# A change to a kernel

A Trainium2 kernel in Tile. Each change is traced through the code before it is run; then its result is given, and at the end why.

## The inputs

From the reference program:

~~~python
D_MODEL = 1024
BATCH = 1
SEQ = 1024
DEPTH = 1
GRID_W = 64
CTX_LEN = 256
N_MOD = 6
MLSTM_HEADS = 4
MLSTM_DQK = 128
MLSTM_DV = 256
MLSTM_CHUNK = 64
CONV_K = 5
DIFF_HEADS = 8
DIFF_HEAD_DIM = 64
Q_BLOCK = 128
ROPE_BASE = 10000.0
ROPE_AXIS_DIM = DIFF_HEAD_DIM // 2
ROPE_FREQS = ROPE_AXIS_DIM // 2
FFN_HIDDEN = -(-8 * D_MODEL // (3 * 256)) * 256
M_QK_W = MLSTM_HEADS * MLSTM_DQK
M_V_W = MLSTM_HEADS * MLSTM_DV
M_GATES = 4 * MLSTM_HEADS
DA_W = DIFF_HEADS * 2 * DIFF_HEAD_DIM
IN_SIZES = (M_QK_W, M_QK_W, M_V_W, M_V_W, M_GATES, DA_W, DA_W, DA_W, D_MODEL, D_MODEL)
IN_WIDTH = sum(IN_SIZES)
IN_SPLIT_POINTS = tuple(int(s) for s in np.cumsum(IN_SIZES)[:-1])
kernel_name = 'hybrid_mlstm_diffattn_dit_block'
_drawn_inputs = setup_inputs
def setup_inputs(seed: int = 0) -> dict:
    key = jax.random.key(seed)
    ks = jax.random.split(key, 32)
    def nrm(k, shape, s):
        return jax.random.normal(k, shape, jnp.float32) * s
    fg_base = jnp.linspace(3.0, 6.0, MLSTM_HEADS, dtype=jnp.float32)[None, :]
    b_gate = jnp.concatenate([
        nrm(ks[9], (DEPTH, MLSTM_HEADS), 0.1),
        fg_base + nrm(ks[10], (DEPTH, MLSTM_HEADS), 0.1),
        nrm(ks[11], (DEPTH, MLSTM_HEADS), 0.1),
        fg_base + nrm(ks[12], (DEPTH, MLSTM_HEADS), 0.1)], axis=-1)
    return {
        'x': nrm(ks[0], (BATCH, SEQ, D_MODEL), 1.0),
        'c': nrm(ks[1], (BATCH, D_MODEL), 1.0),
        'ctx': nrm(ks[2], (BATCH, CTX_LEN, D_MODEL), 1.0),
        'c_ctx': nrm(ks[3], (D_MODEL,), 1.0),
        'w_mod': nrm(ks[4], (DEPTH, D_MODEL, N_MOD * D_MODEL), D_MODEL ** -0.5),
        'b_mod': nrm(ks[5], (DEPTH, N_MOD * D_MODEL), 0.02),
        'norm1': 1.0 + nrm(ks[6], (DEPTH, D_MODEL), 0.02),
        'norm2': 1.0 + nrm(ks[7], (DEPTH, D_MODEL), 0.02),
        'w_in': nrm(ks[8], (DEPTH, D_MODEL, IN_WIDTH), D_MODEL ** -0.5),
        'b_gate': b_gate,
        'conv_w': nrm(ks[13], (DEPTH, CONV_K, 2 * M_QK_W), CONV_K ** -0.5),
        'conv_b': nrm(ks[14], (DEPTH, 2 * M_QK_W), 0.02),
        'mlstm_norm': 1.0 + nrm(ks[15], (DEPTH, M_V_W), 0.02),
        'q_norm': 1.0 + nrm(ks[16], (DEPTH, DIFF_HEAD_DIM), 0.02),
        'k_norm': 1.0 + nrm(ks[17], (DEPTH, DIFF_HEAD_DIM), 0.02),
        'lam_vecs': nrm(ks[18], (DEPTH, 4, DIFF_HEAD_DIM), 0.1),
        'diff_norm': 1.0 + nrm(ks[19], (DEPTH, 2 * DIFF_HEAD_DIM), 0.02),
        'w_branch_a': nrm(ks[20], (DEPTH, M_V_W, D_MODEL), M_V_W ** -0.5),
        'w_branch_b': nrm(ks[21], (DEPTH, DA_W, D_MODEL), DA_W ** -0.5),
        'w_out': nrm(ks[22], (DEPTH, D_MODEL, D_MODEL), D_MODEL ** -0.5),
        'w_ffn_in': nrm(ks[23], (DEPTH, D_MODEL, 2 * FFN_HIDDEN), D_MODEL ** -0.5),
        'w_ffn_out': nrm(ks[24], (DEPTH, FFN_HIDDEN, D_MODEL), FFN_HIDDEN ** -0.5),
    }
def setup_inputs(seed=0):
    import zlib
    import numpy as np
    out = dict(_drawn_inputs(seed))
    spreads = {}
    factors = {'norm1': 8.0,
     'norm2': 11.518,
     'conv_b': 200.0,
     'mlstm_norm': 94.022,
     'q_norm': 8.0,
     'k_norm': 8.0,
     'diff_norm': 80.003}
    for name, (base, spread) in spreads.items():
        noise = np.random.default_rng([zlib.crc32(name.encode()), seed]).standard_normal(out[name].shape)
        drawn = base * np.exp(spread * noise) if base else spread * noise
        out[name] = jnp.asarray(drawn.astype(out[name].dtype))
    for name, factor in factors.items():
        out[name] = (out[name] * factor).astype(out[name].dtype)
    return out
~~~

## The kernel

This version passes the check below. Parts that the changes do not touch are left out, as marked.

~~~python
# ... lines 1 to 3 stand in the diff
import concourse.bass as bass
import concourse.tile as tile
from concourse import mybir
F32 = mybir.dt.float32
F32R = mybir.dt.float32r
AF = mybir.ActivationFunctionType
ALU = mybir.AluOpType
AX = mybir.AxisListType
PSUM = bass.MemoryType.PSUM
DRAM = bass.MemoryType.DRAM
P = 128
D = 1024
S = 1024
CT = 256
KK = D // P
NT = S // P
NCT = CT // P
TOK = S + CT
NCH = TOK // P
MH = 4
DK = 128
DV = 256
CONV = 5
AH = 8
HD = 64
KEYS = TOK
HID = 2816
NHID = HID // P
# ... lines 32 to 46 stand in the diff
        r = raw.tile([P, width], F32, name="wr", tag=f"wr{width}")
        nc.sync.dma_start(r, src)
        hi = wp.tile([P, width], F32R, name="wh", tag=f"wh{width}")
        lo = wp.tile([P, width], F32R, name="wl", tag=f"wl{width}")
        nc.gpsimd.tensor_scalar(out=hi, in0=r, scalar1=1.0, scalar2=1.0, op0=ALU.mult, op1=ALU.mult)
        nc.vector.tensor_tensor(out=lo, in0=r, in1=hi.bitcast(F32), op=ALU.subtract)
        return hi, lo
    def dump(self, name, ap, sl=None):
        if name in self.dbg:
            d = self.dbg[name]
            self.nc.sync.dma_start(d if sl is None else d[sl], ap)
    def constants(self, st):
        nc, a = self.nc, self.a
        c = self.cst = self.pool(st, "cst")
        self.ident = c.tile([P, P], F32, name="ident")
        nc.sync.dma_start(self.ident, a["k_ident"])
# ... lines 63 to 77 left out
    def mod_tile(self, wp, ps, t, pieces=4):
        nc = self.nc
        R = ps.tile([P, 512], F32, name="modR", tag="modR")
        w = wp.tile([P, KK, 512], F32, name="wm", tag="wm")
        for i in range(pieces):
            k = KK // pieces
            nc.sync.dma_start(w[:, i * k:(i + 1) * k, :], self.a["w_mod"][t][:, i * k:(i + 1) * k, :])
        for kk in range(KK):
            g = kk % 4
            nc.tensor.matmul(R[32 * g:32 * g + 32, :], self.cpad[:, kk, :], w[:, kk, :],
                             start=(kk < 4), stop=(kk >= 4), skip_group_check=True)
        rs = wp.tile([P, 512], F32, name="modRs", tag="modRs")
        nc.scalar.copy(rs, R)
        return rs
    def mod_columns(self, ps, rs, t):
        nc = self.nc
        pc = ps.tile([P, 4, 2], F32, name="modC", tag="modC")
        for m in range(4):
            nc.tensor.matmul(pc[:, m, :], rs[:, m * P:(m + 1) * P], self.sel, start=True, stop=True)
        nc.vector.tensor_tensor(out=self.mod[:, 4 * t:4 * t + 4, :], in0=pc,
                                in1=self.cols[:, 4 * t:4 * t + 4].unsqueeze(2).to_broadcast([P, 4, 2]), op=ALU.add)
    def rstd_of(self, pool, ssq, n, count, scale=1.0):
        nc = self.nc
        v = pool.tile([P, n], F32, name="rsv", tag=f"rsv{n}")
        nc.gpsimd.tensor_scalar(out=v, in0=ssq, scalar1=1.0 / count, scalar2=EPS, op0=ALU.mult, op1=ALU.add)
        r = pool.tile([P, n], F32, name="rsr", tag=f"rsr{n}")
        nc.gpsimd.tensor_tensor(out=r, in0=v, in1=self.phalf[:, :n], op=ALU.pow)
        return r
    def phase_norm1(self):
        nc, a = self.nc, self.a
        with ExitStack() as st:
            p = self.pool(st, "n1", side="right", bufs=2)
            raw = self.pool(st, "n1raw", side="right", bufs=1)
            ps = self.pool(st, "n1ps", space=PSUM, bufs=2)
            groups = [("c", 0, 2), ("x", 0, 4), ("x", 4, 4)]
            xr = []
            for gi, (src, t0, n) in enumerate(groups):
                for t in range(t0, t0 + n):
                    x = raw.tile([P, D], F32, name="xr", tag="xr", bufs=10)
# ... lines 117 to 125 stand in the diff
                xs = []
                for t in range(n):
                    x = xr[i]
                    i += 1
                    junk = p.tile([P, D], F32, name="junk", tag="junk")
                    ssq = p.tile([P, 1], F32, name="ssq", tag="ssq")
                    nc.scalar.activation(junk, x, AF.Square, accum_out=ssq)
                    r = self.rstd_of(p, ssq, 1, D)
                    nc.vector.tensor_scalar(out=x, in0=x, scalar1=r, scalar2=None, op0=ALU.mult)
                    xs.append(x)
                xt = raw.tile([P, KK, n * P], F32, name="xt", tag=f"xt{gi}")
                xts.append(xt)
                for kk in range(KK):
                    pt = ps.tile([P, n * P], F32, name="pt", tag="pt")
                    for t in range(n):
                        nc.tensor.transpose(pt[:, t * P:(t + 1) * P], xs[t][:, kk * P:(kk + 1) * P], self.ident)
                    nc.scalar.copy(xt[:, kk, :], pt)
            for r in range(2):
                nc.vector.scalar_tensor_tensor(out=self.gn[:, :, r], in0=self.mod[:, 8:16, r], scalar=1.0,
                                               in1=self.cols[:, 48:56], op0=ALU.add, op1=ALU.mult)
            for gi, (src, t0, n) in enumerate(groups):
                r = 1 if src == "c" else 0
                hi_t, lo_t = (self.CH, self.CL) if src == "c" else (self.XH, self.XL)
                for kk in range(KK):
                    xt = xts[gi][:, kk, :]
                    hi = hi_t[:, kk, t0 * P:(t0 + n) * P]
                    lo = lo_t[:, kk, t0 * P:(t0 + n) * P]
                    nc.vector.tensor_scalar(out=xt, in0=xt, scalar1=self.gn[:, kk, r:r + 1],
                                            scalar2=self.mod[:, kk, r:r + 1], op0=ALU.mult, op1=ALU.add)
                    nc.scalar.copy(hi, xt)
                    nc.vector.tensor_tensor(out=lo, in0=xt, in1=hi.bitcast(F32), op=ALU.subtract)
# ... lines 157 to 165 left out
    def xpairs(self, t0, n, ctx=False):
        h, l = (self.CH, self.CL) if ctx else (self.XH, self.XL)
        return [(h[:, kk, t0:t0 + n], l[:, kk, t0:t0 + n]) for kk in range(KK)]
    def gates(self, wpools, ps, rows_out):
        nc, a, tc = self.nc, self.a, self.tc
        AT, ET = self.AT, self.ET
        with ExitStack() as st:
            p = self.pool(st, "gt", side="left")
            wh, wl = self.split_w(wpools, "g", a["w_g"], 1024)
            whv, wlv = wh.rearrange("p (k m) -> p k m", k=KK), wl.rearrange("p (k m) -> p k m", k=KK)
# ... lines 176 to 203 left out
            av = ig.rearrange("p (c s) -> p c s", c=NCH)
# ... lines 205 to 245 left out
            for c in range(NCH):
                pt = ps.tile([P, P], F32, name="gpt", tag="tr")
# ... lines 248 to 252 left out
    def qk_conv(self, wpools, ps, work, h, which, out):
        nc, a = self.nc, self.a
        ci = which * MH + h
        wh, wl = self.split_w(wpools, "qk", a["w_qk"][h, which], 1024)
        whv, wlv = wh.rearrange("p (k m) -> p k m", k=KK), wl.rearrange("p (k m) -> p k m", k=KK)
        wpair = [(whv[:, kk, :], wlv[:, kk, :]) for kk in range(KK)]
        for T, ctx, dest in out:
# ... lines 260 to 275 left out
    def phase_mlstm(self, hA_d):
        nc, a = self.nc, self.a
        with ExitStack() as st:
# ... lines 279 to 290 left out
            raw = self.pool(st, "mraw", side="right", bufs=2)
# ... lines 292 to 295 left out
            qk = self.pool(st, "mqk", side="right", bufs=2)
# ... lines 297 to 305 left out
    def proj256(self, wpools, src):
        out = []
        for half in range(2):
            wh, wl = self.split_w(wpools, "v", src[half], 1024)
# ... lines 310 to 312 left out
    def mlstm_head(self, wpools, ps, wk, vp, j, h, qT, kT, rows, mn, maskd, hA_d):
# ... lines 314 to 317 left out
        order = [0, 1, 2, 9, 3, 8, 4, 7, 5, 6]
# ... lines 319 to 334 left out
        for s in range(NCH):
            for d in range(2):
# ... lines 337 to 369 left out
                if s < NCH - 1:
                    pk = ps.tile([P, P], F32, name="pk", tag="tr")
                    nc.tensor.transpose(pk, kT[:, tok], self.ident)
                    kw = j.tile([P, P], F32, name="kw", tag=f"kw{d}")
# ... lines 374 to 383 left out
    def mlstm_out(self, ps, wk, j, h, t, wo, hs, mn, hA_d):
        nc = self.nc
        po = ps.tile([P, DV], F32, name="po", tag="pj")
        self.mm3(po, self.xpairs(t * P, P), wo)
        so = j.tile([P, DV], F32, name="so", tag="so")
        nc.scalar.activation(so, po, AF.Tanh, scale=0.5)
        nc.vector.tensor_scalar(out=so, in0=so, scalar1=0.5, scalar2=0.5, op0=ALU.mult, op1=ALU.add)
        nc.vector.tensor_tensor(out=so, in0=so, in1=mn[:, h * DV:(h + 1) * DV], op=ALU.mult)
        jk = j.tile([P, DV], F32, name="jk", tag="jk")
        ssq = j.tile([P, 1], F32, name="ssqh", tag="ssqh")
        nc.scalar.activation(jk, hs[:, t, :], AF.Square, accum_out=ssq)
        r = self.rstd_of(j, ssq, 1, DV)
        nc.vector.scalar_tensor_tensor(out=so, in0=hs[:, t, :], scalar=r, in1=so, op0=ALU.mult, op1=ALU.mult)
        pt = ps.tile([P, 2, P], F32, name="pht", tag="tr")
        for m in range(2):
            nc.tensor.transpose(pt[:, m, :], so[:, m * P:(m + 1) * P], self.ident)
        stg = j.tile([P, 2, P], F32, name="stg", tag="stg")
        nc.scalar.copy(stg, pt)
        nc.sync.dma_start(hA_d[2 * h:2 * h + 2, :, t * P:(t + 1) * P].rearrange("m p s -> p m s"), stg)
    def phase_attn(self, hB_d):
        nc, a = self.nc, self.a
        with ExitStack() as st:
            c = self.pool(st, "ac", side="right")
            C2 = c.tile([P, NT, 2, HD], F32, name="C2")
            S2 = c.tile([P, NT, 2, HD], F32, name="S2")
            kg = c.tile([P, HD], F32, name="kg")
            dn = c.tile([P, 1], F32, name="dn")
            nlam = c.tile([P, 1], F32, name="nlam")
            nc.sync.dma_start(dn, a["diff_norm"])
            nc.vector.tensor_scalar(out=dn, in0=dn, scalar1=1.0 - LAM_INIT, scalar2=None, op0=ALU.mult)
            nc.sync.dma_start(kg, a["qkn"][1, 0].partition_broadcast(P))
            with ExitStack() as st2:
                t = self.pool(st2, "at", side="right")
                gq = t.tile([P, 2, 2, HD], F32, name="gq")
                nc.sync.dma_start(gq.rearrange("p a b f -> p (a b f)"),
                                  a["qkn"].rearrange("a b f -> (a b f)").partition_broadcast(P))
                cs = t.tile([P, NT, 2, HD], F32, name="cs")
                nc.sync.dma_start(cs, a["k_rope"])
                for w in range(2):
                    for (dst, ai) in ((C2, 0), (S2, 1)):
                        nc.gpsimd.tensor_tensor(out=dst[:, :, w, :], in0=cs[:, :, ai, :],
                                                in1=gq[:, w, ai, :].unsqueeze(1).to_broadcast([P, NT, HD]), op=ALU.mult)
                lv = t.tile([P, 4, HD], F32, name="lv")
                nc.sync.dma_start(lv.rearrange("p a f -> p (a f)"),
                                  a["lam_vecs"].rearrange("a f -> (a f)").partition_broadcast(P))
                pr = t.tile([P, 2, HD], F32, name="lpr")
                nc.vector.tensor_tensor(out=pr, in0=lv[:, 0:4:2, :], in1=lv[:, 1:4:2, :], op=ALU.mult)
                l2 = t.tile([P, 2], F32, name="l2")
                nc.vector.reduce_sum(l2, pr, axis=AX.X)
                nc.scalar.activation(l2, l2, AF.Exp)
# ... lines 434 to 467 stand in the diff
            wh, wl = self.split_w(wpools, "da", self.a["w_da"][h, i], 768)
            whv, wlv = wh.rearrange("p (k m) -> p k m", k=2), wl.rearrange("p (k m) -> p k m", k=2)
            w += [(whv[:, kk, :], wlv[:, kk, :]) for kk in range(2)]
        hd["w"] = w
    def attn_proj(self, ps, j, hd, t):
        nc = self.nc
        ctx = t >= NT
        n = 256 if ctx else 384
        o = 384 - n
        pp = ps.tile([P, 384], F32, name="pp", tag="pp")
        w = [(wh[:, o:384], wl[:, o:384]) for wh, wl in hd["w"]]
        self.mm3(pp[:, o:384], self.xpairs((t - NT if ctx else t) * P, P, ctx), w)
        V = hd["V"]
# ... lines 481 to 593 stand in the diff
            raw = self.pool(st, "graw", side="right", bufs=2)
            wp = self.pool(st, "gw", side="right", bufs=3)
            ps = self.pool(st, "gps", space=PSUM, bufs=4)
            j = self.pool(st, "gj", side="right", bufs=2)
            xst = self.xst
            def load_h(pool, src, key):
                out = []
                for kk in range(KK):
                    r = raw.tile([P, S], F32, name="hraw", tag="wr1024")
                    nc.sync.dma_start(r, src[kk])
                    hi = pool.tile([P, S], F32R, name="hh", tag=f"hh{kk}")
                    lo = pool.tile([P, S], F32R, name="hl", tag=f"hl{kk}")
                    nc.scalar.copy(hi, r)
                    nc.vector.tensor_tensor(out=lo, in0=r, in1=hi.bitcast(F32), op=ALU.subtract)
                    out.append((hi, lo))
# ... lines 609 to 614 left out
            def weights(src):
                wh, wl = self.split_w((raw, wp), "m", src, 1024)
                whv, wlv = wh.rearrange("p (k m) -> p k m", k=KK), wl.rearrange("p (k m) -> p k m", k=KK)
                return [(whv[:, kk, :], wlv[:, kk, :]) for kk in range(KK)]
            xm = [(self.XH[:, kk, :], self.XL[:, kk, :]) for kk in range(KK)]
            def sig(dst, p):
                nc.scalar.activation(dst, p, AF.Tanh, scale=0.5)
                nc.gpsimd.tensor_scalar(out=dst, in0=dst, scalar1=0.5, scalar2=0.5, op0=ALU.mult, op1=ALU.add)
            with ExitStack() as st2:
                hp = self.pool(st2, "hA", side="left")
# ... lines 625 to 636 left out
            sgp = self.pool(st, "gsg", side="right", bufs=1)
# ... lines 638 to 656 left out
    def phase_mod2(self):
        nc, a = self.nc, self.a
        with ExitStack() as st:
# ... lines 660 to 663 left out
            for gi, t in ((0, 4), (0, 5), (1, 10), (1, 11)):
                rs = self.mod_tile(p, ps, t)
# ... lines 666 to 673 left out
    def phase_out(self, y, x1, XH2, XL2):
        nc, a = self.nc, self.a
        with ExitStack() as st:
            raw = self.pool(st, "oraw", side="right", bufs=1)
# ... lines 678 to 683 left out
            for half in range(2):
                w = []
                for i in range(4):
                    wh, wl = self.split_w((raw, wp), "o", a["w_out"][half, i], 1024)
# ... lines 688 to 690 left out
                for t in range(NT):
# ... lines 692 to 697 left out
                    po = ps.tile([P, 512], F32, name="poo", tag="poo")
# ... lines 699 to 702 left out
                    if half == 1:
                        jk = j.tile([P, D], F32, name="n2s", tag="n2s", bufs=1)
# ... lines 705 to 708 left out
                        for k4 in range(2):
                            pt = ps.tile([P, 4, P], F32, name="pt2", tag="pt2")
                            xt = j.tile([P, 4, P], F32, name="xt2", tag="xt2")
                            for k in range(4):
                                kk = k4 * 4 + k
                                nc.tensor.transpose(pt[:, k, :], jk[:, kk * P:(kk + 1) * P], self.ident)
                            for k in range(4):
                                kk = k4 * 4 + k
                                nc.vector.tensor_scalar(out=xt[:, k, :], in0=pt[:, k, :], scalar1=self.gn[:, kk, 2:3],
                                                        scalar2=self.mod[:, 24 + kk, 0:1], op0=ALU.mult, op1=ALU.add)
                            hi = XH2[:, 4 * k4:4 * k4 + 4, ts]
# ... lines 720 to 722 left out
    def phase_ffn(self, x1, XH2, XL2, out):
        nc, a = self.nc, self.a
        parts = [4, 4, 4, 4, 3, 3]
        with ExitStack() as st:
            raw = self.pool(st, "fraw", side="right", bufs=2)
            wp = self.pool(st, "fw", side="right", bufs=3)
            wo = self.pool(st, "fwo", side="right", bufs=4)
            ps = self.pool(st, "fps", space=PSUM, bufs=2)
            j = self.pool(st, "fj", side="right", bufs=2)
            up = self.pool(st, "fu", side="right", bufs=4)
            gp = self.pool(st, "fg", side="right", bufs=1)
            g2 = gp.tile([P, D], F32, name="g2")
            nc.sync.dma_start(g2, self.g_d[1])
            xm = [(XH2[:, kk, :], XL2[:, kk, :]) for kk in range(KK)]
            h0 = 0
            for pi, np_ in enumerate(parts):
                us, ws = [], []
                for i in range(np_):
                    hid = h0 + i
                    wpair = []
                    for ab in range(2):
                        wh, wl = self.split_w((raw, wp), "fi", a["w_fi"][hid, ab], 1024)
                        whv, wlv = wh.rearrange("p (k m) -> p k m", k=KK), wl.rearrange("p (k m) -> p k m", k=KK)
                        wpair.append([(whv[:, kk, :], wlv[:, kk, :]) for kk in range(KK)])
# ... lines 747 to 749 left out
                    for t0 in (0, 512):
# ... lines 751 to 754 left out
                        sas.append(sa)
                    for ti, t0 in enumerate((0, 512)):
# ... lines 757 to 760 left out
                        nc.scalar.copy(uh[:, t0:t0 + 512], sa)
                        nc.vector.tensor_tensor(out=ul[:, t0:t0 + 512], in0=sa, in1=uh[:, t0:t0 + 512].bitcast(F32),
                                                op=ALU.subtract)
                    us.append((uh, ul))
                    ws.append(self.split_w((raw, wo), "fo", a["w_fo"][hid], 1024))
                for t in range(NT):
                    ts = slice(t * P, (t + 1) * P)
                    for half in range(2):
                        hs = slice(half * 512, half * 512 + 512)
                        po = ps.tile([P, 512], F32, name="pfo", tag="pfo")
                        self.mm3(po, [(u[:, ts], l[:, ts]) for u, l in us], [(h[:, hs], l[:, hs]) for h, l in ws])
                        gy = j.tile([P, 512], F32, name="fgy", tag="fgy")
                        nc.vector.tensor_tensor(out=gy, in0=po, in1=g2[:, hs], op=ALU.mult)
                        nc.gpsimd.tensor_tensor(out=x1[:, t, hs], in0=x1[:, t, hs], in1=gy, op=ALU.add)
                    if pi == len(parts) - 1:
                        nc.sync.dma_start(out[ts, :], x1[:, t, :])
                h0 += np_
# ... lines 778 to 783 stand in the diff
            hB_d = dr.tile([AH, P, S], F32, name="hB_d")
            self.g_d = dr.tile([2, P, D], F32, name="g_d")
            self.xst = ExitStack()
            xp = self.pool(self.xst, "xn", side="left")
            self.XH = xp.tile([P, KK, S], F32R, name="XH")
            self.XL = xp.tile([P, KK, S], F32R, name="XL")
            cst2 = ExitStack()
            cp = self.pool(cst2, "cn", side="left")
            self.CH = cp.tile([P, KK, CT], F32R, name="CH")
            self.CL = cp.tile([P, KK, CT], F32R, name="CL")
            self.phase_norm1()
            self.dump("xh", self.XH.bitcast(F32))
# ... lines 796 to 803 left out
            self.phase_attn(hB_d)
            if upto == "attn":
                self.copy_dram("hB", hB_d); cst2.close(); self.xst.close(); return
# ... lines 807 to 809 left out
            yp = self.pool(yst, "y", side="right")
            y = yp.tile([P, KK, S], F32, name="y")
            self.phase_merge(hA_d, hB_d, y)
            self.dump("yT", y)
            x1p = self.pool(st, "x1", side="left")
            x1 = x1p.tile([P, NT, D], F32, name="x1")
            x2p = self.pool(st, "xn2", side="left")
# ... lines 817 to 824 left out
def rope_constants():
    rows = S // 64
    row = np.repeat(np.arange(rows, dtype=np.float32), 64)
    col = np.tile(np.arange(64, dtype=np.float32), rows)
    inv = np.float32(10000.0) ** (-np.arange(16, dtype=np.float32) / np.float32(16))
    ang = np.concatenate([row[:, None] * inv, col[:, None] * inv], axis=-1).astype(np.float32)
    cos, sin = np.cos(ang).astype(np.float32), np.sin(ang).astype(np.float32)
    t = np.zeros((S, 2, HD), np.float32)
# ... lines 833 to 844 left out
def arrange(inputs):
    f = {k: np.asarray(v) for k, v in inputs.items()}
    w_in = f["w_in"][0]
    cuts = np.cumsum([512, 512, 1024, 1024, 16, 1024, 1024, 1024, 1024, 1024])
# ... lines 849 to 866 left out
    A["convw"] = np.concatenate([f["conv_w"][0].T.reshape(8, P, CONV), f["conv_b"][0].reshape(8, P, 1)],
                                axis=2).transpose(1, 0, 2)
# ... lines 869 to 894 left out
def kernel(**inputs):
# ... lines 896 to 899 left out
    aps = {}
    for n, v in arrays.items():
        aps[n] = nc.dram_tensor(n, v.shape, mybir.dt.from_np(v.dtype), kind="ExternalInput").ap()
    aps["out"] = nc.dram_tensor("out", (S, D), F32, kind="ExternalOutput").ap()
# ... lines 904 to 907 left out
~~~

## The check

Each version is built for the chip and then run in the instruction-level simulator with its race detector on. The run must end, and the outputs must be finite and agree with the reference within bounds. A version can fail by a data race, a semaphore race, a deadlock, NaN or inf, wrong values, a read of memory that it has not written, or a refusal by the build. The simulator fills memory that was never written with NaN and refuses most reads of bytes that still belong to an earlier tile. Tile gives a tile its slot at its first write; tiles of one tag take their slots in the order in which the code first writes them, while other ready work may be reordered; a deadlock over slots is found when the kernel is built. The race detector takes semaphore waits and drains, with what follows from them, as order. Queue order serves between TensorE's matmuls and transposes, except in the row-tile case below; on another engine it does not order a compute instruction's write after an earlier compute instruction's read, whatever the distance. It also counts as data races, when nothing orders them, two engines on one PSUM bank and 32-partition quadrant, reads included; two matmuls from different row tiles of one tiling mode into one bank and quadrant; and two Pool instructions in which different Q7 cores both read or both write the same 16 partitions, the cores being counted from each operand's start partition. A wait on an engine's compute instruction covers its earlier compute instructions. Most reads of SBUF or PSUM bytes last written under another tensor's name are refused, padding included.

## Change 1, to the kernel above

~~~diff
--- before.py
+++ after.py
@@ -1,3 +1,4 @@
+import heapq
 import math
 from contextlib import ExitStack
 import numpy as np
@@ -32,15 +33,192 @@
 EPS = 1e-6
 LAM_INIT = 0.8 - 0.6 * math.exp(-0.3 * 0)
 BIG = 1e30
+DEBUG = None
+class Engine:
+    def __init__(self, rec, name):
+        self._rec, self._name = rec, name
+    def __getattr__(self, func):
+        return lambda *args, **kw: self._rec.add(self._name, func, args, kw)
+class Recorder:
+    DELAY = {"tensor": 0.2, "scalar": 0.15, "vector": 0.17, "gpsimd": 0.15, "sync": 0.0}
+    SAME = {"tensor": 0.0, "scalar": 0.1, "vector": 0.127, "gpsimd": 0.09, "sync": 0.0}
+    def __init__(self, nc):
+        self.nc = nc
+        for e in self.DELAY:
+            setattr(self, e, Engine(self, e))
+        self.rank = 0.0
+        self.clear()
+    def clear(self):
+        self.ops, self.preds, self.hist = [], [], {}
+    @staticmethod
+    def region(ap):
+        dims = ap.ap
+        if ap.space == DRAM:
+            lo = ap.offset + sum(min(0, s * (n - 1)) for s, n in dims)
+            hi = ap.offset + sum(max(0, s * (n - 1)) for s, n in dims) + 1
+            return 0, 1, lo, hi
+        p0 = ap.start_partition()
+        row = dims[0][0]
+        off = ap.offset - p0 * row
+        lo = off + sum(min(0, s * (n - 1)) for s, n in dims[1:])
+        hi = off + sum(max(0, s * (n - 1)) for s, n in dims[1:]) + 1
+        if ap.space == PSUM:
+            return 0, P, 0, 4096
+        return p0, p0 + dims[0][1], lo, hi
+    def add(self, eng, func, args, kw):
+        aps = [v for v in args if isinstance(v, bass.AP)]
+        named = [k for k in kw if isinstance(kw[k], bass.AP)]
+        outs = []
+        if "out" in kw:
+            outs.append(kw["out"])
+        else:
+            outs.append(aps.pop(0))
+        if "accum_out" in kw:
+            outs.append(kw["accum_out"])
+        ins = aps + [kw[k] for k in named if k not in ("out", "accum_out")]
+        i = len(self.ops)
+        preds = set()
+        for wr, group in ((False, ins), (True, outs)):
+            for ap in group:
+                p0, p1, f0, f1 = self.region(ap)
+                h = self.hist.setdefault(ap.name, [])
+                keep = []
+                shared = ap.space == PSUM
+                for e in h:
+                    if e[0] < p1 and p0 < e[1] and e[2] < f1 and f0 < e[3]:
+                        other = shared and (e[5] == i or self.ops[e[5]][0] != eng)
+                        if (wr or e[4] or other) and e[5] != i:
+                            preds.add(e[5])
+                        if wr and p0 <= e[0] and e[1] <= p1 and f0 <= e[2] and e[3] <= f1:
+                            continue
+                    keep.append(e)
+                keep.append((p0, p1, f0, f1, wr, i))
+                self.hist[ap.name] = keep
+        self.ops.append((eng, func, args, kw, self.rank, self.cost(eng, func, outs, ins, kw)))
+        self.preds.append(preds)
+    @staticmethod
+    def cost(eng, func, outs, ins, kw):
+        n = 1
+        for s, c in outs[0].ap[1:]:
+            n *= c
+        n_in = 1
+        for s, c in ins[0].ap[1:] if ins else ():
+            n_in *= c
+        if eng == "tensor":
+            if func == "transpose":
+                return 0.109
+            if ins[0].dtype == F32R:
+                return n / 2400 * (1 if n >= 256 else 4) + 0.003
+            return max(n / 600 + 0.005, 0.22 if n >= P else 0.43)
+        if eng == "vector":
+            n = max(n, n_in)
+            wide = [a for a in ins if a.size() > P]
+            if func in ("reciprocal",):
+                return 0.065 + 0.00615 * n
+            fast = len(wide) <= 1 and all(a.space != PSUM for a in ins + outs) and func != "reduce_max" and func != "reduce_sum"
+            return 0.07 + (0.00052 if fast else 0.00104) * n + 0.06 * sum(a.size() == P for a in ins[1:])
+        if eng == "scalar":
+            return 0.05 + 0.00083 * n + (0.09 if "accum_out" in kw else 0.0) + 0.1 * sum(a.size() == P for a in ins[1:])
+        if eng == "gpsimd":
+            if func == "tensor_tensor":
+                return (0.1 + 0.002 * n) if kw["op"] != ALU.pow else 0.3 + 0.17 * n
+            return 0.1 + 0.00105 * n
+        return outs[0].nbytes() / 360e3
+    def order(self):
+        ops, preds = self.ops, self.preds
+        n = len(ops)
+        succ = [[] for _ in range(n)]
+        left = [len(p) for p in preds]
+        for i, p in enumerate(preds):
+            for q in p:
+                succ[q].append(i)
+        ready = [0.0] * n
+        free = {e: 0.0 for e in self.DELAY}
+        dma = 0.0
+        waiting = {e: [] for e in self.DELAY}
+        avail = {e: [] for e in self.DELAY}
+        for i in range(n):
+            if not left[i]:
+                heapq.heappush(waiting[ops[i][0]], (0.0, i))
+        out = []
+        while len(out) < n:
+            best = None
+            for e in free:
+                w, av = waiting[e], avail[e]
+                while w and w[0][0] <= free[e] + 0.02:
+                    r, i = heapq.heappop(w)
+                    heapq.heappush(av, (ops[i][4], i))
+                if av:
+                    t, i = free[e], av[0][1]
+                elif w:
+                    t, i = w[0]
+                else:
+                    continue
+                if best is None or t < best[0]:
+                    best = (t, e, i, bool(av))
+            t, e, i, from_av = best
+            heapq.heappop(avail[e] if from_av else waiting[e])
+            t = max(t, ready[i])
+            c = ops[i][5]
+            if e == "sync":
+                free[e] = t + 0.08
+                dma = max(dma, t + 0.6) + c
+                end = dma + 1.6
+            else:
+                end = free[e] = t + c
+            out.append((t, i))
+            for k in succ[i]:
+                d = self.SAME[e] if ops[k][0] == e else self.DELAY[e]
+                ready[k] = max(ready[k], end + d)
+                left[k] -= 1
+                if not left[k]:
+                    heapq.heappush(waiting[ops[k][0]], (ready[k], k))
+        self.span = max(free.values())
+        if DEBUG is not None:
+            DEBUG.append((self.span, [(t, ops[i][5], ops[i][0], ops[i][1], ops[i][2], ops[i][3], i) for t, i in out], preds))
+        return [i for _, i in out]
+    def flush(self):
+        for i in self.order():
+            eng, func, args, kw = self.ops[i][:4]
+            getattr(getattr(self.nc, eng), func)(*args, **kw)
+        self.clear()
+class Slots:
+    def __init__(self, pool, bufs, psum):
+        self.pool, self.bufs, self.psum = pool, bufs, psum
+        self.tags = {}
+    def tile(self, shape, dtype, name, tag=None, bufs=None):
+        tag = tag or name
+        n = 1
+        for d in shape[1:]:
+            n *= d
+        if tag not in self.tags:
+            size = -(-n // 512) * 512 if self.psum else n
+            self.tags[tag] = [[self.pool.tile([P, size], dtype, name=f"{name}{i}", tag=f"{tag}_{i}", bufs=1)
+                               for i in range(bufs or self.bufs)], 0, shape[0], n]
+        t = self.tags[tag]
+        buf = t[0][t[1] % len(t[0])]
+        t[1] += 1
+        v = buf[0:shape[0], 0:n]
+        if len(shape) == 2:
+            return v
+        names = "abcd"[:len(shape) - 1]
+        return v.rearrange("p (" + " ".join(names) + ") -> p " + " ".join(names),
+                           **{x: d for x, d in zip(names[1:], shape[2:])})
 class Net:
     def __init__(self, tc, a, dbg=None):
-        self.tc, self.nc, self.a = tc, tc.nc, a
+        self.tc, self.nc, self.a = tc, Recorder(tc.nc), a
         self.dbg = dbg or {}
     def pool(self, st, name, bufs=1, space=None, side=None):
-        kw = dict(name=name, bufs=bufs, side=side, reuse_waits="tile")
+        kw = dict(name=name, bufs=1, side=side)
+        if space != DRAM:
+            kw["reuse_waits"] = "tile"
         if space is not None:
             kw["space"] = space
-        return st.enter_context(self.tc.tile_pool(**kw))
+        p = st.enter_context(self.tc.tile_pool(**kw))
+        if space == DRAM:
+            return p
+        st.callback(self.nc.flush)
+        return Slots(p, bufs, space == PSUM)
     def split_w(self, pools, key, src, width):
         nc = self.nc
         raw, wp = pools
@@ -117,9 +295,8 @@
                     nc.sync.dma_start(x, a["ctx" if src == "c" else "x"][t * P:(t + 1) * P, :])
                     xr.append(x)
                 if gi == 0:
-                    mods = [self.mod_tile(p, ps, t) for t in (0, 1, 2, 3)]
-                    for t in range(4):
-                        self.mod_columns(ps, mods[t], t)
+                    for m in range(4):
+                        self.mod_columns(ps, self.mod_tile(p, ps, m), m)
             xts = []
             i = 0
             for gi, (src, t0, n) in enumerate(groups):
@@ -434,34 +611,73 @@
                 nc.vector.tensor_tensor(out=nlam, in0=l2[:, 1:2], in1=l2[:, 0:1], op=ALU.subtract)
                 nc.vector.tensor_scalar(out=nlam, in0=nlam, scalar1=-LAM_INIT, scalar2=None, op0=ALU.add)
             self.ac = dict(C2=C2, S2=S2, kg=kg, dn=dn, nlam=nlam)
-            raw = self.pool(st, "araw", side="right", bufs=3)
+            raw = self.pool(st, "araw", side="right", bufs=2)
             wp = self.pool(st, "aw", side="right", bufs=4)
             ps = self.pool(st, "aps", space=PSUM, bufs=1)
             kv = self.pool(st, "akv", side="right", bufs=2)
             j = self.pool(st, "aj", side="right", bufs=2)
-            Sc = ps.tile([P, 2 * KEYS], F32, name="Sc")
-            heads = [None] * AH
-            heads[0] = self.attn_head_alloc(kv, 0)
+            self.ps = ps
+            self.X = ps.tile([P, 512], F32, name="X")
+            heads = {0: self.attn_head_alloc(kv, 0)}
+            nc.rank = -3.0
+            order = [NT + t for t in range(NCT)] + list(range(NT))
             self.attn_weights((raw, wp), heads[0], 0)
-            for t in range(NCH):
-                self.attn_proj(ps, j, heads[0], t)
-            for h in range(AH):
-                if h + 1 < AH:
+            lag = None
+            for t in order:
+                fin = self.attn_proj(ps, j, heads[0], t)
+                if lag:
+                    lag()
+                lag = fin
+            lag()
+            G = AH * NT
+            q = self.attn_query(j, heads[0], 0)
+            cur = self.attn_scores1(j, heads[0], q)
+            self.attn_scores2(j, heads[0], q, cur)
+            q = self.attn_query(j, heads[0], 1)
+            tail = lag = None
+            for g in range(G):
+                h, qt = divmod(g, NT)
+                if qt == 0 and h + 1 < AH:
+                    nc.rank = g + 0.4
                     heads[h + 1] = self.attn_head_alloc(kv, h + 1)
                     self.attn_weights((raw, wp), heads[h + 1], h + 1)
-                nxt = list(range(NCH)) if h + 1 < AH else []
-                for qt in range(NT):
-                    self.attn_tile(ps, j, Sc, heads[h], h, qt, hB_d)
-                    for _ in range(2 if qt < 2 else 1):
-                        if nxt:
-                            self.attn_proj(ps, j, heads[h + 1], nxt.pop(0))
-                heads[h] = None
+                    todo = list(order)
+                nex = None
+                if g + 1 < G:
+                    hd = heads[(g + 1) // NT]
+                    nc.rank = g
+                    nex = self.attn_scores1(j, hd, q)
+                    nc.rank = g + 0.1
+                    self.attn_scores2(j, hd, q, nex)
+                if g + 2 < G:
+                    nc.rank = g + 0.15
+                    q = self.attn_query(j, heads[(g + 2) // NT], (g + 2) % NT)
+                nc.rank = g + 0.2
+                fin = self.attn_values(j, heads[h], h, qt, cur, hB_d)
+                if tail:
+                    nc.rank = g + 0.4
+                    tail()
+                tail = fin
+                if h + 1 < AH:
+                    nc.rank = g + 0.6
+                    n = (2, 2, 2, 1, 1, 1, 1, 0)[qt]
+                    for _ in range(n):
+                        fin = self.attn_proj(ps, j, heads[h + 1], todo.pop(0))
+                        if lag:
+                            lag()
+                        lag = fin
+                    if not todo and lag:
+                        lag()
+                        lag = None
+                cur = nex
+            tail()
+            nc.rank = 0.0
     def attn_head_alloc(self, kv, h):
         return dict(
             B=kv.tile([P, 2, KEYS], F32R, name="B", tag="B"),
             V=kv.tile([P, NCH, 2 * P], F32R, name="V", tag="V"),
-            RQ=kv.tile([P, NT, P], F32, name="RQ", tag="RQ"),
-            rq=kv.tile([P, NT, 2], F32, name="rq", tag="rq"))
+            RQ=kv.tile([P, NT, P], F32, name="RQ", tag="RQ", bufs=1),
+            rq=kv.tile([P, NT, 2], F32, name="rq", tag="rq", bufs=1))
     def attn_weights(self, wpools, hd, h):
         w = []
         for i in range(4):
@@ -481,113 +697,127 @@
         nc.scalar.copy(V[:, t, 0:P], pp[:, 256:384])
         nc.vector.tensor_tensor(out=V[:, t, P:2 * P], in0=pp[:, 256:384], in1=V[:, t, 0:P].bitcast(F32), op=ALU.subtract)
         g0 = o // HD
-        G = 4 - g0
         qk = j.tile([P, 4, HD], F32, name="qk", tag="qk")
         nc.scalar.copy(qk[:, g0:4, :], pp[:, o:256].rearrange("p (g f) -> p g f", f=HD))
         sq = j.tile([P, 4, HD], F32, name="sq", tag="sq", bufs=1)
-        nc.scalar.activation(sq[:, g0:4, :], pp[:, o:256].rearrange("p (g f) -> p g f", f=HD), AF.Square)
+        nc.scalar.activation(sq[:, g0:4, :], qk[:, g0:4, :], AF.Square)
         ssq = j.tile([P, 4], F32, name="assq", tag="assq")
         nc.vector.reduce_sum(ssq[:, g0:4], sq[:, g0:4, :], axis=AX.X)
         rs = j.tile([P, 4], F32, name="ars", tag="ars")
         nc.gpsimd.tensor_scalar(out=rs[:, g0:4], in0=ssq[:, g0:4], scalar1=1.0 / HD, scalar2=EPS, op0=ALU.mult, op1=ALU.add)
         nc.gpsimd.tensor_tensor(out=rs[:, g0:4], in0=rs[:, g0:4], in1=self.phalf[:, g0:4], op=ALU.pow)
+        C2, S2 = self.ac["C2"], self.ac["S2"]
+        two = lambda x: x.unsqueeze(2).to_broadcast([P, 2, 2, HD])
+        grp = lambda x: x.rearrange("p (w s) f -> p w s f", w=2)
         if not ctx:
             nc.gpsimd.tensor_scalar(out=hd["rq"][:, t, :], in0=rs[:, 0:2], scalar1=HD ** -0.5, scalar2=1.0,
                                     op0=ALU.mult, op1=ALU.mult)
-            C2, S2 = self.ac["C2"], self.ac["S2"]
-            qs = j.tile([P, 4, HD], F32, name="qs", tag="qs")
+            qs = j.tile([P, 4, HD], F32, name="qs", tag="qs", bufs=1)
             nc.scalar.copy(qs.rearrange("p g (a b f) -> p (g a) b f", a=2, b=2)[:, :, ::-1, :],
-                           pp[:, 0:256].rearrange("p (g b f) -> p g b f", b=2, f=16))
-            for w2 in range(2):
-                g = slice(2 * w2, 2 * w2 + 2)
-                nc.gpsimd.tensor_tensor(out=qk[:, g, :], in0=qk[:, g, :],
-                                        in1=C2[:, t, w2, :].unsqueeze(1).to_broadcast([P, 2, HD]), op=ALU.mult)
-                nc.gpsimd.tensor_tensor(out=qs[:, g, :], in0=qs[:, g, :],
-                                        in1=S2[:, t, w2, :].unsqueeze(1).to_broadcast([P, 2, HD]), op=ALU.mult)
-            nc.vector.tensor_tensor(out=hd["RQ"][:, t, :].rearrange("p (g f) -> p g f", g=2), in0=qk[:, 0:2, :],
+                           qk.rearrange("p g (a b f) -> p (g a) b f", a=2, b=2))
+            nc.gpsimd.tensor_tensor(out=grp(qk), in0=grp(qk), in1=two(C2[:, t]), op=ALU.mult)
+            nc.gpsimd.tensor_tensor(out=grp(qs), in0=grp(qs), in1=two(S2[:, t]), op=ALU.mult)
+            nc.gpsimd.tensor_tensor(out=hd["RQ"][:, t, :].rearrange("p (g f) -> p g f", g=2), in0=qk[:, 0:2, :],
                                     in1=qs[:, 0:2, :], op=ALU.add)
-            nc.vector.tensor_tensor(out=qk[:, 2:4, :], in0=qk[:, 2:4, :], in1=qs[:, 2:4, :], op=ALU.add)
+            nc.gpsimd.tensor_tensor(out=qk[:, 2:4, :], in0=qk[:, 2:4, :], in1=qs[:, 2:4, :], op=ALU.add)
         else:
-            nc.vector.tensor_tensor(out=qk[:, 2:4, :], in0=qk[:, 2:4, :],
+            nc.gpsimd.tensor_tensor(out=qk[:, 2:4, :], in0=qk[:, 2:4, :],
                                     in1=self.ac["kg"].unsqueeze(1).to_broadcast([P, 2, HD]), op=ALU.mult)
-        kd = j.tile([P, 2, 2, HD], F32, name="kd", tag="kd")
+        def finish():
+            kd = j.tile([P, 2, 2, HD], F32, name="kd", tag="kd", bufs=1)
+            for s in range(2):
+                nc.scalar.activation(kd[:, s, :, :], qk[:, 2 + s, :].unsqueeze(1).to_broadcast([P, 2, HD]), AF.Copy,
+                                     scale=rs[:, 2 + s:3 + s])
+            pk = self.X[:, 256:512].rearrange("p (s m) -> p s m", s=2)
+            for s in range(2):
+                nc.tensor.transpose(pk[:, s, :], kd[:, s, :, :].rearrange("p a f -> p (a f)"), self.ident)
+            B = hd["B"][:, :, t * P:(t + 1) * P]
+            nc.scalar.copy(B, pk)
+            nc.vector.tensor_tensor(out=B[64:128], in0=pk[64:128], in1=B[64:128].bitcast(F32), op=ALU.subtract)
+        return finish
+    def qk_product(self, Sc, X, B):
+        for half in range(2):
+            for c in range(0, KEYS, 512):
+                n = min(512, KEYS - c)
+                self.nc.tensor.matmul(Sc[:, c:c + n], X[half], B[:, c:c + n], start=(half == 0), stop=(half == 1))
+    def soft_exp(self, j, Sc, out, s):
+        nc = self.nc
+        nb = j.tile([P, 1], F32, name="nb", tag=f"nb{s}")
+        nc.vector.reduce_max(nb, Sc, axis=AX.X, negate=True)
+        zz = j.tile([P, 1], F32, name="zz", tag=f"zz{s}")
+        nc.scalar.activation(out, Sc, AF.Exp, bias=nb, scale=1.0, accum_out=zz)
+        return zz
+    def attn_query(self, j, hd, qt):
+        nc = self.nc
+        qd = j.tile([P, 2, 2, HD], F32, name="qd", tag="qd", bufs=1)
         for s in range(2):
-            nc.vector.tensor_scalar(out=kd[:, s, :, :], in0=qk[:, 2 + s, :].unsqueeze(1).to_broadcast([P, 2, HD]),
-                                    scalar1=rs[:, 2 + s:3 + s], scalar2=None, op0=ALU.mult)
-        pk = ps.tile([P, 2, P], F32, name="pk", tag="tr")
-        for s in range(2):
-            nc.tensor.transpose(pk[:, s, :], kd[:, s, :, :].rearrange("p a f -> p (a f)"), self.ident)
-        B = hd["B"][:, :, t * P:(t + 1) * P]
-        nc.scalar.copy(B, pk)
-        nc.vector.tensor_tensor(out=B[64:128], in0=pk[64:128], in1=B[64:128].bitcast(F32), op=ALU.subtract)
-    def attn_tile(self, ps, j, Sc, hd, h, qt, hB_d):
-        nc = self.nc
-        qd = j.tile([P, 2, 2, HD], F32, name="qd", tag="qd")
-        nc.gpsimd.tensor_scalar(out=qd, in0=hd["RQ"][:, qt, :].rearrange("p (s f) -> p s f", s=2).unsqueeze(2)
-                                .to_broadcast([P, 2, 2, HD]), scalar1=1.0, scalar2=1.0, op0=ALU.mult, op1=ALU.mult)
-        pq = ps.tile([P, 2, P], F32, name="pq", tag="tr")
+            nc.gpsimd.tensor_scalar(out=qd[:, s], in0=hd["RQ"][:, qt, s * HD:(s + 1) * HD].unsqueeze(1)
+                                    .to_broadcast([P, 2, HD]), scalar1=hd["rq"][:, qt, s:s + 1], scalar2=1.0,
+                                    op0=ALU.mult, op1=ALU.mult)
+        pq = self.X[:, 256:512].rearrange("p (s m) -> p s m", s=2)
         for s in range(2):
             nc.tensor.transpose(pq[:, s, :], qd[:, s, :, :].rearrange("p a f -> p (a f)"), self.ident)
         Ah = j.tile([P, 2, P], F32R, name="Ah", tag="Ah")
         Al = j.tile([P, 2, P], F32R, name="Al", tag="Al")
         nc.scalar.copy(Ah, pq)
         nc.vector.tensor_tensor(out=Al, in0=pq, in1=Ah.bitcast(F32), op=ALU.subtract)
-        cuts = [[(0, 512), (512, 1024), (1024, 1280)], [(0, 256), (256, 768), (768, 1280)]]
-        e, z = [], []
-        for s in range(2):
-            for X in (Ah, Al):
-                for (a0, a1) in cuts[s]:
-                    nc.tensor.matmul(Sc[:, s * KEYS + a0:s * KEYS + a1], X[:, s, :], hd["B"][:, s, a0:a1],
-                                     start=(X is Ah), stop=(X is Al))
-            ss = Sc[:, s * KEYS:(s + 1) * KEYS]
-            mx = j.tile([P, 1], F32, name="mx", tag=f"mx{s}")
-            nc.vector.reduce_max(mx, ss, axis=AX.X)
-            nb = j.tile([P, 1], F32, name="nb", tag=f"nb{s}")
-            nc.vector.tensor_scalar(out=nb, in0=mx, scalar1=hd["rq"][:, qt, s:s + 1], scalar2=-1.0, op0=ALU.mult, op1=ALU.mult)
-            zz = j.tile([P, 1], F32, name="zz", tag=f"zz{s}")
-            if s == 0:
-                ee = j.tile([P, KEYS], F32, name="e1", tag="e1")
-            else:
-                ee = ss
-            nc.scalar.activation(ee, ss, AF.Exp, bias=nb, scale=hd["rq"][:, qt, s:s + 1], accum_out=zz)
-            e.append(ee)
-            z.append(zz)
+        return Ah, Al
+    def big(self):
+        return self.ps.tile([P, 3 * 512], F32, name="T", tag="T", bufs=2)[:, 0:KEYS]
+    def attn_scores1(self, j, hd, q):
+        S1 = self.big()
+        self.qk_product(S1, (q[0][:, 0, :], q[1][:, 0, :]), hd["B"][:, 0, :])
+        e = j.tile([P, KEYS], F32, name="e", tag="e")
+        return dict(e=e, z=self.soft_exp(j, S1, e, 0))
+    def attn_scores2(self, j, hd, q, cur):
+        nc = self.nc
+        S2 = self.big()
+        self.qk_product(S2, (q[0][:, 1, :], q[1][:, 1, :]), hd["B"][:, 1, :])
+        e2 = j.tile([P, KEYS], F32, name="e2", tag="e2", bufs=1)
+        z2 = self.soft_exp(j, S2, e2, 1)
         cf = j.tile([P, 1], F32, name="cf", tag="cf")
-        nc.vector.reciprocal(cf, z[1])
-        nc.vector.tensor_scalar(out=cf, in0=cf, scalar1=z[0], scalar2=self.ac["nlam"], op0=ALU.mult, op1=ALU.mult)
-        w = e[0]
-        nc.vector.scalar_tensor_tensor(out=w, in0=e[1], scalar=cf, in1=w, op0=ALU.mult, op1=ALU.add)
-        po = ps.tile([P, 2 * P], F32, name="po", tag="po")
-        for k0 in range(0, NCH, 4):
-            nk = min(4, NCH - k0)
-            pt = ps.tile([P, 4, P], F32, name="pt", tag="tr")
-            for k in range(nk):
-                nc.tensor.transpose(pt[:, k, :], w[:, (k0 + k) * P:(k0 + k + 1) * P], self.ident)
-            wh = j.tile([P, 4, P], F32R, name="wTh", tag="wTh")
-            wl = j.tile([P, 4, P], F32R, name="wTl", tag="wTl")
-            nc.scalar.copy(wh[:, 0:nk, :], pt[:, 0:nk, :])
-            nc.vector.tensor_tensor(out=wl[:, 0:nk, :], in0=pt[:, 0:nk, :], in1=wh[:, 0:nk, :].bitcast(F32), op=ALU.subtract)
-            for k in range(nk):
-                kk = k0 + k
-                nc.tensor.matmul(po, wh[:, k, :], hd["V"][:, kk, :], start=(kk == 0), stop=False)
-                nc.tensor.matmul(po, wl[:, k, :], hd["V"][:, kk, :], start=False, stop=(kk == NCH - 1))
+        nc.vector.reciprocal(cf, z2)
+        nc.vector.tensor_scalar(out=cf, in0=cf, scalar1=cur["z"], scalar2=self.ac["nlam"], op0=ALU.mult, op1=ALU.mult)
+        w = cur["e"]
+        nc.vector.scalar_tensor_tensor(out=w, in0=e2, scalar=cf, in1=w, op0=ALU.mult, op1=ALU.add)
+    def attn_values(self, j, hd, h, qt, cur, hB_d):
+        nc = self.nc
+        w = cur["e"]
+        po = self.X[:, 0:256]
+        T = self.big()
+        for k in range(NCH):
+            nc.tensor.transpose(T[:, k * P:(k + 1) * P], w[:, k * P:(k + 1) * P], self.ident)
+        wt = j.tile([P, KEYS], F32, name="wT", tag="wT", bufs=1)
+        wh = j.tile([P, KEYS], F32R, name="wTh", tag="wTh", bufs=1)
+        wl = j.tile([P, KEYS], F32R, name="wTl", tag="wTl", bufs=1)
+        nc.scalar.copy(wt, T)
+        for k0, k1 in ((0, 640), (640, 1280)):
+            nc.gpsimd.tensor_scalar(out=wh[:, k0:k1], in0=wt[:, k0:k1], scalar1=1.0, scalar2=1.0, op0=ALU.mult, op1=ALU.mult)
+            nc.vector.tensor_tensor(out=wl[:, k0:k1], in0=wt[:, k0:k1], in1=wh[:, k0:k1].bitcast(F32), op=ALU.subtract)
+        for half, x in enumerate((wh, wl)):
+            for k in range(NCH):
+                nc.tensor.matmul(po, x[:, k * P:(k + 1) * P], hd["V"][:, k, :], start=(half == 0 and k == 0),
+                                 stop=(half == 1 and k == NCH - 1))
         o = j.tile([P, P], F32, name="o", tag="o")
         nc.scalar.copy(o, po[:, P:2 * P])
         nc.vector.tensor_tensor(out=o, in0=po[:, 0:P], in1=o, op=ALU.add)
-        jk = j.tile([P, P], F32, name="ojk", tag="ojk", bufs=1)
+        jk = j.tile([P, 4, HD], F32, name="sq", tag="sq", bufs=1).rearrange("p g f -> p (g f)")[:, 0:P]
         ssq = j.tile([P, 1], F32, name="ossq", tag="ossq")
         nc.scalar.activation(jk, o, AF.Square, accum_out=ssq)
+        z1 = cur["z"]
         ez = j.tile([P, 1], F32, name="ez", tag="ez")
-        nc.vector.tensor_scalar(out=ez, in0=z[0], scalar1=z[0], scalar2=EPS, op0=ALU.mult, op1=ALU.mult)
+        nc.vector.tensor_scalar(out=ez, in0=z1, scalar1=z1, scalar2=EPS, op0=ALU.mult, op1=ALU.mult)
         r = j.tile([P, 1], F32, name="orr", tag="orr")
         nc.vector.scalar_tensor_tensor(out=r, in0=ssq, scalar=1.0 / P, in1=ez, op0=ALU.mult, op1=ALU.add)
         nc.gpsimd.tensor_tensor(out=r, in0=r, in1=self.phalf[:, 0:1], op=ALU.pow)
         nc.gpsimd.tensor_scalar(out=o, in0=o, scalar1=r, scalar2=1.0, op0=ALU.mult, op1=ALU.mult)
-        pt = ps.tile([P, P], F32, name="pto", tag="tr")
-        nc.tensor.transpose(pt, o, self.ident)
-        stg = j.tile([P, P], F32, name="ostg", tag="ostg")
-        nc.scalar.activation(stg, pt, AF.Copy, scale=self.ac["dn"])
-        nc.sync.dma_start(hB_d[h, :, qt * P:(qt + 1) * P], stg)
+        def finish():
+            pt = self.X[:, 0:P]
+            nc.tensor.transpose(pt, o, self.ident)
+            stg = j.tile([P, P], F32, name="ostg", tag="ostg")
+            nc.scalar.activation(stg, pt, AF.Copy, scale=self.ac["dn"])
+            nc.sync.dma_start(hB_d[h, :, qt * P:(qt + 1) * P], stg)
+        return finish
     def phase_merge(self, hA_d, hB_d, y):
         nc, a = self.nc, self.a
         with ExitStack() as st:
@@ -778,6 +1008,7 @@
     def build(self, upto="all"):
         a = self.a
         with ExitStack() as st:
+            st.enter_context(self.tc.manual_schedule())
             self.constants(st)
             dr = self.pool(st, "dr", space=DRAM)
             hA_d = dr.tile([KK, P, S], F32, name="hA_d")
~~~

### Trace

1. Inventory, in diff order.
   - `import heapq`.
   - `Engine`/`Recorder`: every `nc.<engine>` call is stored, given predecessors by tensor name and region, sorted by `order`, and emitted at `flush`.
   - `Slots`: each tag becomes `bufs` fixed buffers, rotated at the `tile()` call.
   - `pool`: real pools have `bufs=1`; a flush callback is registered; the DRAM pool is returned raw.
   - `phase_norm1`: mod tiles and columns alternate.
   - `phase_attn`: `raw` goes from 3 to 2 buffers, `Sc` goes, `X` comes (one bank), and the pipeline runs over `g` with `nc.rank`.
   - `attn_head_alloc`: RQ and rq drop to one buffer.
   - `attn_proj`: reads SBUF copies, moves work to gpsimd, and returns `finish`.
   - `attn_tile` becomes query, scores1, scores2 and values; tag "T" has two buffers of three banks.
   - `build`: `manual_schedule()`.

2. Does reordering lose a dependence? For each operand, `if (wr or e[4] or other) and e[5] != i: preds.add(e[5])` covers RAW, WAR and WAW. History entries are dropped only where a write covers them, and that write already depends on them. PSUM regions are the whole tile (`return 0, P, 0, 4096`), so all writes into one PSUM tile keep recorded order, and reads by different engines are chained too. An in-place operation enters its read first; its own entry is then covered, with no self edge. `order` pops only operations whose `left` is 0, so the emitted order respects every edge. Semaphores still come from the framework's own tracking of that emitted order.

3. When is the flush relative to pool release? `st.callback(self.nc.flush)` is pushed after `enter_context`, so on exit the flush runs before that pool closes. `manual_schedule` is entered first on `st` and so leaves last. The DRAM pool has no callback, but `x1p`, opened later on the same stack, flushes before it.

4. Slot rotation: can a list hold more tiles than there are buffers? The old `mods = [...]` held four modRs with `bufs=2`, and rotation would have overwritten tiles 0 and 1. The new line `self.mod_columns(ps, self.mod_tile(p, ps, m), m)` consumes each at once. `xr` has ten tiles and `bufs=10`. FFN `ws` holds at most 4 with `wo` at 4. `wpair` holds two of `wp`'s 3. Attention weights hold four `wh768` with `wp` at 4. The pools for `proj256` and `phase_out` are in left-out lines, so those counts cannot be formed.

5. One tag with two shapes: `size` comes from the first call. PSUM sizes round up to 512, so "pt" (256, then 512) and "tr" (at most 256) fit. "wr1024" serves both `wr` and `hraw`, 1024 each. "sq" is 256 wide both times, with `[:, 0:P]` taken from it.

6. PSUM banks in attention: X is 1, "pp" is 384 rounded to 512, so 1, and T is 2 × 3 = 6. The total is 8 of 8. `qk_product` cuts at 0, 512 and 1024 with widths 512, 512, 256, each inside one bank. The remaining 256 columns of a T buffer are never read.

7. X holds `po` in 0:256 and transposes in 256:512. Would a transpose clear the accumulation bits in the middle of a group? The Trainium skill's PSUM page says a matmul with `first_mm` clears the bits of the whole 2 KiB bank on the quadrants it writes, and another group open there then loses its sum. The 20 matmuls of `attn_values` are recorded consecutively, from `start=(half == 0 and k == 0)` to `stop=(half == 1 and k == NCH - 1)`. By step 2 the WAW chain over the whole of X forbids any other write between them, whatever the rank. Clearing touches bits, not data, and Ah/Al or B have read their halves before the next write. `tail` writes X[:, 0:P] only after both reads of `po`.

8. RQ with one buffer: head h+1 overwrites head h. Order is 8, 9, 0..7.
   - qt=0: query 2 is read, tokens 8 and 9 write no RQ.
   - qt=1: query 3; tokens 0 and 1, already queried.
   - qt=2: query 4; tokens 2 and 3 are written after being read.
   - qt=3: query 5, token 4. qt=5: query 7, token 6.
   - qt=6: the query is tile 0 of h+1, written at qt=1; token 7 was read at qt=5.
   - qt=7: tile 1 of h+1.

   Counts 2+2+2+1+1+1+1 = 10 = NCH. rq is read only in `attn_query`, so the same trips close it.

9. B of h+1 must be whole before scores1 at qt=7. At qt=6 `todo` empties and `if not todo and lag: lag()` records the last finish. V is complete likewise. B and V alternate in two slots; head h-1's last values are recorded at the previous g, before the new writes. The last trip, g=63: `nex` is None, values use `cur`, `tail()` runs for 62, and the final `tail()` runs for 63.

10. Other lifetimes. `e`, `zz0` and `o` have two buffers: g+1 is allocated while g is live, g+2 only after values(g), and for `o` also after the tail of g. `q` for g+2 is made after scores(g+1). `qk`, `ars`: the lagged finish of t runs after t+1 allocates the other slot. `kd` is used inside finish.

11. Arithmetic. rq (with HD^-0.5) now scales `qd`, so exp uses `scale=1.0` and `negate=True` on the maximum: the same exponent. w = e1 + (z1·nlam/z2)·e2 as before, and ez = z1²·EPS as before. `two(C2[:, t])` is [P,2,1→2,HD] over (w, s), matching the old slices. `qs` is copied from `qk` before the in-place product, held by WAR.

12. Legality: the new gpsimd operands (`wt`, `wh`, `RQ`, `qk` and `qd` among them) are all SBUF; PSUM is read by scalar and vector alone. All Pool operands start at partition 0, so cores match.

13. Space in attention, bytes per partition. Left: XH, XL 65536; CH, CL 16384. Right: ac 8456, raw 6144, wp 24576, kv 20480+20480+4096+64 = 45120, j 43008 plus about 128. The sum is 209352 before padding, against about 208 KiB, leaving about 3,500 for padding and constants. The old sum was about 207.9 thousand, so growth is near 1.4 KiB. Printed constants: ident 512, cpad 1024 if 32 wide, cols about 256, mod about 384, gn about 96: near 2.3 KB. The full list is left out, so the total is probable rather than closed.

14. Weighing: no certain fault appears. The riskiest new access is the shared bank X, closed by `return 0, P, 0, 4096` together with the contiguous matmul loop. Remaining doubts are SBUF space, which would be a build refusal, and unseen held tiles under rotation. The forecast is a pass.

Verdict before the run: it passes the check (chance of passing: 73 in 100).

### Result

The version passed the check.

## Why change 1 passed

A near version read memory that it had not written, or went out of bounds:

~~~text
RuntimeError: Attempt to read data for sbuf tensor B1_4833 (id: 139) accessed memory that's potentially conflicting with
  - xt0_122 (line 196, 
~~~

From that version to this one:

~~~diff
--- before.py
+++ after.py
@@ -650,4 +650,7 @@
                     nc.rank = g + 0.1
                     self.attn_scores2(j, hd, q, nex)
+                if g + 2 < G:
+                    nc.rank = g + 0.15
+                    q = self.attn_query(j, heads[(g + 2) // NT], (g + 2) % NT)
                 nc.rank = g + 0.2
                 fin = self.attn_values(j, heads[h], h, qt, cur, hB_d)
@@ -658,5 +661,5 @@
                 if h + 1 < AH:
                     nc.rank = g + 0.6
-                    n = (2, 1, 1, 1, 1, 1, 2, 1)[qt]
+                    n = (2, 2, 2, 1, 1, 1, 1, 0)[qt]
                     for _ in range(n):
                         fin = self.attn_proj(ps, j, heads[h + 1], todo.pop(0))
@@ -664,10 +667,7 @@
                             lag()
                         lag = fin
-                    if not todo:
+                    if not todo and lag:
                         lag()
                         lag = None
-                if g + 2 < G:
-                    nc.rank = g + 0.3
-                    q = self.attn_query(j, heads[(g + 2) // NT], (g + 2) % NT)
                 cur = nex
             tail()
~~~

The place that could most easily have broken is the hand-over between heads. At qt=7 `attn_scores1` is recorded for tile 0 of head h+1 and reads all 1280 columns of that head's `B`, which only the lagged `finish` closures fill. `n = (2, 2, 2, 1, 1, 1, 1, 0)[qt]` projects the tenth token at qt=6, and `if not todo and lag: lag()` runs its finish in that same trip, so every column is written first. The guard matters because at qt=7 `todo` is empty again and `lag` is None.

The near version's `(2, 1, 1, 1, 1, 1, 2, 1)` also sums to 10 but leaves token 7 for qt=7, after the scores, with token 6's finish still pending. Columns 768 to 1023 of `B` had no writer when scored. Its message names `B1_4833`, in the second `B` buffer, conflicting with `xt0_122`: head 1's first use, over bytes left from norm1. The message does not print the reading instruction, but the code reads `B` only in `qk_product` and in `finish`, there after its own copy has written the same columns, so the read is a score matmul.

The deciding rule comes from the code: `Recorder.add` orders a read only after writes already recorded, so a write recorded later cannot protect it. The refusal of stale bytes comes from the check and the message.

On a chip. No chip run of this version is shown, and a pass in the simulator leaves that open.

The trace in hindsight. Step 9 decided it: `B` of h+1 must be whole before the scores at qt=7, and `todo` empties at qt=6 with the last finish following at once. Step 8's token schedule and its total of 10 recount correctly, as do step 7's 20 matmuls, step 6's 8 banks, and step 13's 209352 bytes before padding and growth near 1.4 KiB. Part of step 4 (`proj256`, `phase_out`) and the constants in step 13 rested on left-out lines. The pass settles both for the build and the simulator: the space sufficed, and no rotated tile showed as a fault.

To carry over. When projections for the next head are spread over the current head's trips with a lagged finish, check that the last finish is recorded before the first score of the next head; a count that sums to the right total is not enough.
